# Per-buffer load semaphores and reordered load/store steps for the three-slot ring that forms the down-projection weight sums

A Trainium2 kernel in raw Bass, reviewed for correctness before it was run.

## The reference

~~~python
import math
import jax, jax.numpy as jnp
from jax import lax
import numpy as np
D_MODEL = 1024
BATCH = 1
SEQ = 512
DEPTH = 1
CHUNK = 64
MEM_LEN = 256
EPS = 1e-6
S5_WIDTH = D_MODEL // 2
S5_GROUP_DIM = 16
S5_GROUPS = S5_WIDTH // S5_GROUP_DIM
S5_STATE = 64
SGU_WIDTH = D_MODEL // 2
SGU_GROUPS = 4
SGU_GROUP_DIM = SGU_WIDTH // SGU_GROUPS
SGU_BLOCK = 2 * CHUNK
XA_HEADS = 4
XA_HEAD_DIM = 128
XA_WIDTH = XA_HEADS * XA_HEAD_DIM
N_BRANCHES = 3
D_FF = -(-8 * D_MODEL // (3 * 256)) * 256
SPLITS = (S5_WIDTH, S5_WIDTH + SGU_WIDTH, S5_WIDTH + 2 * SGU_WIDTH,
          S5_WIDTH + 2 * SGU_WIDTH + XA_WIDTH)
IN_WIDTH = S5_WIDTH + 2 * SGU_WIDTH + XA_WIDTH + N_BRANCHES * D_MODEL
kernel_name = "hybrid_s5_gmlp_memxattn_block"
def _rms(x, g):
    xf = x.astype(jnp.float32)
    y = xf * lax.rsqrt(jnp.mean(xf * xf, axis=-1, keepdims=True) + EPS)
    return (y * g.astype(jnp.float32)).astype(x.dtype)
def _layernorm(x, g, b):
    xf = x.astype(jnp.float32)
    mu = jnp.mean(xf, axis=-1, keepdims=True)
    var = jnp.mean(jnp.square(xf - mu), axis=-1, keepdims=True)
    y = (xf - mu) * lax.rsqrt(var + EPS)
    return (y * g.astype(jnp.float32) + b.astype(jnp.float32)).astype(x.dtype)
def _s5_combine(e1, e2):
    a1r, a1i, b1r, b1i = e1
    a2r, a2i, b2r, b2i = e2
    ar = a1r * a2r - a1i * a2i
    ai = a1r * a2i + a1i * a2r
    br = a2r * b1r - a2i * b1i + b2r
    bi = a2r * b1i + a2i * b1r + b2i
    return ar, ai, br, bi
def _s5(u, a_re, a_im, log_dt, bm_re, bm_im, cm_re, cm_im, d_skip):
    bsz, seq, _ = u.shape
    uf = u.astype(jnp.float32)
    ug = uf.reshape(bsz, seq, S5_GROUPS, S5_GROUP_DIM)
    ar = a_re.astype(jnp.float32)
    ai = a_im.astype(jnp.float32)
    dt = jnp.exp(log_dt.astype(jnp.float32))[:, None]
    mag = jnp.exp(ar * dt)
    ab_re = mag * jnp.cos(ai * dt)
    ab_im = mag * jnp.sin(ai * dt)
    nr = ab_re - 1.0
    den = ar * ar + ai * ai
    f_re = (nr * ar + ab_im * ai) / den
    f_im = (ab_im * ar - nr * ai) / den
    br = bm_re.astype(jnp.float32)
    bi = bm_im.astype(jnp.float32)
    bb_re = f_re[..., None] * br - f_im[..., None] * bi
    bb_im = f_re[..., None] * bi + f_im[..., None] * br
    bu_re = jnp.einsum('blgh,gph->blgp', ug, bb_re)
    bu_im = jnp.einsum('blgh,gph->blgp', ug, bb_im)
    a_re_seq = jnp.broadcast_to(ab_re, (1, seq, S5_GROUPS, S5_STATE))
    a_im_seq = jnp.broadcast_to(ab_im, (1, seq, S5_GROUPS, S5_STATE))
    _, _, s_re, s_im = lax.associative_scan(
        _s5_combine, (a_re_seq, a_im_seq, bu_re, bu_im), axis=1)
    y = (jnp.einsum('blgp,ghp->blgh', s_re, cm_re.astype(jnp.float32))
         - jnp.einsum('blgp,ghp->blgh', s_im, cm_im.astype(jnp.float32)))
    y = y.reshape(bsz, seq, S5_WIDTH) + d_skip.astype(jnp.float32) * uf
    return y.astype(u.dtype)
def _sgu(zu, zv, g_sgu, beta_sgu, w_s, b_s):
    bsz, seq, _ = zu.shape
    u = jax.nn.gelu(zu)
    v = _layernorm(jax.nn.gelu(zv), g_sgu, beta_sgu)
    v = v.reshape(bsz, seq // SGU_BLOCK, SGU_BLOCK, SGU_GROUPS, SGU_GROUP_DIM)
    mask = jnp.tril(jnp.ones((SGU_BLOCK, SGU_BLOCK), dtype=w_s.dtype))
    w = w_s * mask[None]
    sv = jnp.einsum('gts,bcsgd->bctgd', w, v) + b_s.T[None, None, :, :, None]
    return u * sv.reshape(bsz, seq, SGU_WIDTH)
def _mem_xattn(zq, mem, g_mem, w_kv):
    bsz, seq, _ = zq.shape
    q = zq.reshape(bsz, seq, XA_HEADS, XA_HEAD_DIM)
    kv = _rms(mem, g_mem) @ w_kv
    k, v = jnp.split(kv, 2, axis=-1)
    k = k.reshape(bsz, MEM_LEN, XA_HEADS, XA_HEAD_DIM)
    v = v.reshape(bsz, MEM_LEN, XA_HEADS, XA_HEAD_DIM)
    s = jnp.einsum('blhd,bmhd->bhlm', q, k).astype(jnp.float32) * (XA_HEAD_DIM ** -0.5)
    p = jax.nn.softmax(s, axis=-1).astype(v.dtype)
    o = jnp.einsum('bhlm,bmhd->blhd', p, v)
    return o.reshape(bsz, seq, XA_WIDTH)
def setup_inputs(seed: int = 0) -> dict:
    key = jax.random.key(seed)
    ks = jax.random.split(key, 32)
    def nrm(k, shape, scale):
        return jax.random.normal(k, shape, jnp.float32) * scale
    def gain(k, shape):
        return 1.0 + 0.05 * jax.random.normal(k, shape, jnp.float32)
    L = DEPTH
    G, P, H = S5_GROUPS, S5_STATE, S5_GROUP_DIM
    a_re = -0.5 * jnp.exp(0.1 * jax.random.normal(ks[5], (L, G, P), jnp.float32))
    a_im = (math.pi * jnp.arange(P, dtype=jnp.float32))[None, None, :] + \
        0.1 * jax.random.normal(ks[6], (L, G, P), jnp.float32)
    log_dt = jax.random.uniform(ks[7], (L, G), jnp.float32,
                                minval=math.log(1e-3), maxval=math.log(1e-1))
    return {
        "x": jax.random.normal(ks[0], (BATCH, SEQ, D_MODEL), jnp.float32),
        "mem": jax.random.normal(ks[1], (BATCH, MEM_LEN, D_MODEL), jnp.float32),
        "g_mix": gain(ks[2], (L, D_MODEL)),
        "w_in": nrm(ks[3], (L, D_MODEL, IN_WIDTH), D_MODEL ** -0.5),
        "b_gate": nrm(ks[4], (L, N_BRANCHES * D_MODEL), 0.02),
        "a_re": a_re,
        "a_im": a_im,
        "log_dt": log_dt,
        "bm_re": nrm(ks[8], (L, G, P, H), (2 * H) ** -0.5),
        "bm_im": nrm(ks[9], (L, G, P, H), (2 * H) ** -0.5),
        "cm_re": nrm(ks[10], (L, G, H, P), (2 * P) ** -0.5),
        "cm_im": nrm(ks[11], (L, G, H, P), (2 * P) ** -0.5),
        "d_skip": nrm(ks[12], (L, S5_WIDTH), 1.0),
        "w_glu": nrm(ks[13], (L, S5_WIDTH, S5_WIDTH), S5_WIDTH ** -0.5),
        "b_glu": nrm(ks[14], (L, S5_WIDTH), 0.02),
        "g_sgu": gain(ks[15], (L, SGU_WIDTH)),
        "beta_sgu": nrm(ks[16], (L, SGU_WIDTH), 0.02),
        "w_s": nrm(ks[17], (L, SGU_GROUPS, SGU_BLOCK, SGU_BLOCK), SGU_BLOCK ** -0.5),
        "b_s": gain(ks[18], (L, SGU_GROUPS, SGU_BLOCK)),
        "g_mem": gain(ks[19], (L, D_MODEL)),
        "w_kv": nrm(ks[20], (L, D_MODEL, 2 * XA_WIDTH), D_MODEL ** -0.5),
        "w_a_out": nrm(ks[21], (L, S5_WIDTH, D_MODEL), S5_WIDTH ** -0.5),
        "w_b_out": nrm(ks[22], (L, SGU_WIDTH, D_MODEL), SGU_WIDTH ** -0.5),
        "w_c_out": nrm(ks[23], (L, XA_WIDTH, D_MODEL), XA_WIDTH ** -0.5),
        "w_out": nrm(ks[24], (L, D_MODEL, D_MODEL), D_MODEL ** -0.5),
        "g_ffn": gain(ks[25], (L, D_MODEL)),
        "w_gate": nrm(ks[26], (L, D_MODEL, D_FF), D_MODEL ** -0.5),
        "w_up": nrm(ks[27], (L, D_MODEL, D_FF), D_MODEL ** -0.5),
        "w_down": nrm(ks[28], (L, D_FF, D_MODEL), D_FF ** -0.5),
        "g_final": gain(ks[29], (D_MODEL,)),
    }
def reference(x, mem, g_mix, w_in, b_gate, a_re, a_im, log_dt, bm_re, bm_im, cm_re, cm_im,
              d_skip, w_glu, b_glu, g_sgu, beta_sgu, w_s, b_s, g_mem, w_kv,
              w_a_out, w_b_out, w_c_out, w_out, g_ffn, w_gate, w_up, w_down, g_final):
    bsz, seq, _ = x.shape
    for l in range(DEPTH):
        h = _rms(x, g_mix[l])
        z = h @ w_in[l]
        za, zu, zv, zq, zg = jnp.split(z, SPLITS, axis=-1)
        ya = jax.nn.gelu(_s5(za, a_re[l], a_im[l], log_dt[l], bm_re[l], bm_im[l],
                             cm_re[l], cm_im[l], d_skip[l]))
        ya = (ya * jax.nn.sigmoid(ya @ w_glu[l] + b_glu[l])) @ w_a_out[l]
        yb = _sgu(zu, zv, g_sgu[l], beta_sgu[l], w_s[l], b_s[l]) @ w_b_out[l]
        yc = _mem_xattn(zq, mem, g_mem[l], w_kv[l]) @ w_c_out[l]
        gates = jax.nn.sigmoid(zg + b_gate[l]).reshape(bsz, seq, N_BRANCHES, D_MODEL)
        merged = gates[:, :, 0] * ya + gates[:, :, 1] * yb + gates[:, :, 2] * yc
        x = x + merged @ w_out[l]
        hf = _rms(x, g_ffn[l])
        x = x + (jax.nn.silu(hf @ w_gate[l]) * (hf @ w_up[l])) @ w_down[l]
    return _rms(x, g_final)
_drawn_inputs = setup_inputs
def setup_inputs(seed=0):
    import zlib
    import numpy as np
    out = dict(_drawn_inputs(seed))
    spreads = {}
    factors = {'b_gate': 8.0,
     'a_re': 64.0,
     'a_im': 40.016,
     'log_dt': 41.208,
     'bm_re': 55.928,
     'bm_im': 57.84,
     'cm_re': 56.816,
     'cm_im': 56.848,
     'b_glu': 64.0,
     'g_sgu': 17.824,
     'beta_sgu': 43.817,
     'b_s': 13.293,
     'g_mem': 8.0,
     'w_glu': 4.121,
     'g_ffn': 5.179}
    for name, (base, spread) in spreads.items():
        noise = np.random.default_rng([zlib.crc32(name.encode()), seed]).standard_normal(out[name].shape)
        drawn = base * np.exp(spread * noise) if base else spread * noise
        out[name] = __import__('jax').numpy.asarray(drawn.astype(out[name].dtype))
    for name, factor in factors.items():
        out[name] = (out[name] * factor).astype(out[name].dtype)
    return out
~~~

## The kernel before

This version failed with a semaphore race:

~~~text
SemaphoreRace: DVE (I-2369) waits for semaphore $214 mix_loaded >= 16, which can be met by SP (I-305) (incremented it to 16) and also by SP (I-311) (incremented it to 32): on hardware the wait may pass after either.
~~~

Parts that the change does not touch are left out, as marked.

~~~python
from contextlib import ExitStack
import concourse.bass as bass
import numpy as np
from concourse import mybir
P = 128
D = 1024
T = 512
M = 256
KD = D // P
WB = 512
KB = WB // P
FF = 2816
KF = FF // P
HALF = T // 2
HEADS = 4
EPS = 1e-6
SCALE = 128.0 ** -0.5
TILE = 1024
BLOCKS = 16
ROUND = 4
ROUNDS = BLOCKS // ROUND
L = 4
NC = T // L
CH = 32
T_ZA, T_ZV = 0, 4
T_QK = 8
T_VU = 16
T_J1 = 24
T_J2 = T_J1 + 6 * 4
T_GLU = T_J2 + 4
T_WO = T_J2 + 14
T_FF = T_WO + KD
T_DN = T_FF + 4 * (KF // 2)
TILES = T_DN + KF
PAIRS = KF // 2
GROUPS = ((0, 2), (2, 5), (5, 8), (8, 11))
UNITS = PAIRS + 2 * len(GROUPS)
WARM_UP = 10
RAW = 2
NS = 2
AHEAD = 6
C_GMIX, C_GMEM, C_GFFN, C_GFIN = 0, 8, 16, 24
C_BGATE = 32
C_BGLU = C_BGATE + 24
C_ID = C_BGLU + 4
C_ARE = C_ID + P
C_AIM, C_LDT = C_ARE + 16, C_ARE + 32
C_BRE = C_ARE + 48
C_BIM = C_BRE + 256
C_CRE = C_BIM + 256
C_CIM = C_CRE + 256
C_D = C_CIM + 256
N_SMALL = C_D + 16
TWO_PI = 2 * np.pi
ROUNDER = 12582912.0
PI_HI = 6.28125
PI_MID = float(np.float32(round((TWO_PI - PI_HI) * 2 ** 20) / 2 ** 20))
PI_LO = float(np.float32(TWO_PI - PI_HI - PI_MID))
HALF_PI = float(np.float32(np.pi / 2))
SIN_MAX = 3.1415925
def build(nc, xt_d, xtok_d, mem_d, mtok_d, small_d, sgu_d, row_d, w_d, mix_d, half_d, out_d):
    F = mybir.dt.float32
    R = mybir.dt.float32r
    ACT = mybir.ActivationFunctionType
    ALU = mybir.AluOpType
    AX = mybir.AxisListType.X
    ds = bass.ds
    with ExitStack() as ctx:
        def sem(name):
            return ctx.enter_context(nc.semaphore(name))
# ... lines 71 to 106 left out
        UNIT_SLOT = (0, 1, 2, 3, 4, 5, 6, 0, 1, 2, 6)
        UNIT_DVE = (6, 8)
        UNIT_POOL = tuple(k for k in range(PAIRS) if k not in UNIT_DVE)
# ... lines 110 to 165 left out
        mix = at("mix", o_e + 8192, [P, 4, WB])
        mix_ring = [mix, at("mix_b", o_uc, [P, 4, WB]), at("mix_c", o_u, [P, 4, WB])]
        zg = at("zg", o_e, [P, 4, T])
        std = at("std", o_s + (4 * C_BRE + 63) // 64 * 64, [P, T])
# ... lines 170 to 186 left out
        o_d3 = o_d2 + 2560
        (eps, hbias, tstd, trstd, mtstd, mtrstd, tssq) = (
            at(n, o_d3 + 128 * i, shape) for i, (n, shape) in enumerate((
                ("eps", [P, 1]), ("hbias", [P, 28]), ("tstd", [P, 4]), ("trstd", [P, 4]),
                ("mtstd", [P, 2]), ("mtrstd", [P, 2]), ("tssq", [P, 6]))))
        assert o_d3 + 128 * 7 <= nc.sbuf_usable_end, o_d3 + 128 * 7 - nc.sbuf_usable_end
        (stats, mv, vrs, vstd, smx, snm, ssum, srec) = (
            at(n, o_s + (4 * C_BRE + 63) // 64 * 64 + 128 * i, shape) for i, (n, shape) in enumerate((
                ("stats", [P, 4, 6]), ("mv", [P, 4, 2]), ("vrs", [P, 4]), ("vstd", [P, 4]),
                ("smx", [P, 16]), ("snm", [P, 16]), ("ssum", [P, 16]), ("srec", [P, 16]))))
        bank = [ctx.enter_context(nc.psum_tensor(f"bank{i}", [P, T], F)) for i in range(8)]
        ident = small[:, C_ID:C_ID + P]
        def fv(t):
            return t.bitcast(F)
        def flat(ap):
            return ap.rearrange("p a b -> p (a b)")
        def sems(names):
            return [sem(n) for n in names.split()]
        raw_loaded = [sem(f"raw_loaded{i}") for i in range(RAW)]
        first_loaded = [sem(f"first_loaded{i}") for i in range(4)]
        w_rounded, w_ready, w_half, first_rounded = sems("w_rounded w_ready w_half first_rounded")
        w_used = sem("w_used")
        X_PARTS = ((0, 1), (1, 2), (2, 3), (3, 4), (4, 6), (6, 8))
        x_loaded = [sem(f"x_loaded{i}") for i in range(len(X_PARTS))]
        vec_loaded, small_loaded, mem_loaded, sgu_loaded = sems(
            "vec_loaded small_loaded mem_loaded sgu_loaded")
        xtok_loaded = [sem(f"xtok_loaded{i}") for i in range(4)]
        mtok_loaded = sem("mtok_loaded")
        consts, wst_masked, hbias_ready, tables_ready = sems("consts wst_masked hbias_ready tables_ready")
        dve_step = sem("dve_step")
        NORM_KEYS = {"x": ("hi", "lo"), "m": ("hi", "lo"), "f": ("sq", "sum", "ssq", "std", "hi", "lo")}
        norms = {n: dict(zip(keys, sems(" ".join(f"{n}_{k}" for k in keys)))) for n, keys in NORM_KEYS.items()}
        tok_sq, tok_std, diag_x, diag_m, wide_x, wide_m, rstd_ready, mrstd_ready = sems(
            "tok_sq tok_std diag_x diag_m wide_x wide_m rstd_ready mrstd_ready")
        za_taken, zv_taken, zq_taken, k_taken, v_taken, zu_scaled, zu_ready = sems(
            "za_taken zv_taken zq_taken k_taken v_taken zu_scaled zu_ready")
        var_ready, vstd_ready, vln_ready = sems("var_ready vstd_ready vln_ready")
        sgu_done, sgu_taken, yb_f, yb_hi_s, yb_lo_s = sems("sgu_done sgu_taken yb_f yb_hi_s yb_lo_s")
        sc_done, mx_ready, exp_done, srec_ready, p_ready = sems("sc_done mx_ready exp_done srec_ready p_ready")
        pt_done, pt_act, pt_dve, pv_done, o_hi_s, o_lo_s = sems("pt_done pt_act pt_dve pv_done o_hi_s o_lo_s")
        dt_ready, ang_ready, trig_ready = sems("dt_ready ang_ready trig_ready")
        j1_g, j1_th, j1_merge = sems("j1_g j1_th j1_merge")
        uc_ready, pow_ready, pads_ready, ca0_ready, ba_ready, ca_ready = sems(
            "uc_ready pow_ready pads_ready ca0_ready ba_ready ca_ready")
        gt_done, gt_ready, toep_ready, vin_done, st_ready, y_done, y_taken = sems(
            "gt_done gt_ready toep_ready vin_done st_ready y_done y_taken")
        ya_hi_s, ya_lo_s, glu_th, y2_f, y2_hi_s, y2_lo_s = sems("ya_hi_s ya_lo_s glu_th y2_f y2_hi_s y2_lo_s")
        j2_g, j2_th, j2_prod, j2_m, j2_hi, j2_lo = sems("j2_g j2_th j2_prod j2_m j2_hi j2_lo")
        x1_ready = sem("x1_ready")
        ff_g, ff_u, ff_silu, ff_act, ff_sum, ff_hi, ff_lo = sems("ff_g ff_u ff_silu ff_act ff_sum ff_hi ff_lo")
        mix_loaded, mixed, mix_stored, half_stored = sems("mix_loaded mixed mix_stored half_stored")
        unit_loaded = [sem(f"unit_loaded{i}") for i in range(7)]
        unit_half, unit_dve, p5_done, s1_ready, s5_ready = sems("unit_half unit_dve p5_done s1_ready s5_ready")
        load3 = [sem(f"load3_{i}") for i in range(3)]
        rounded3, ready3, used3 = sems("rounded3 ready3 used3")
        half_loaded = [sem(f"half_loaded{i}") for i in range(len(GROUPS))]
        half_hi, half_lo, sums_ready, p2_done, c_ready = sems("half_hi half_lo sums_ready p2_done c_ready")
        x1_turned, dn_done, o_sq, o_bias, o_std, o_rec, x2g_ready = sems(
            "x1_turned dn_done o_sq o_bias o_std o_rec x2g_ready")
        row_loaded, out_dve, out_act, out_stored = sems("row_loaded out_dve out_act out_stored")
        def before(eng, *sems):
            for x in sems:
                eng.drain().then_inc(x, 1)
        SCORE_BANK, PT_BANK = (0, 2, 0, 0), (2, 2, 0, 2)
        SGU_BANK = (6, 7, 0, 1)
        J2_TILE = [T_J2 + t for t in (0, 1, 2, 3, 6, 7, 10, 11)]
        J2_OUT = [T_J2 + t for t in (8, 9, 12, 13)]
        Y_BANK, G_BANK = (2, 3, 6, 7), (0, 1, 4, 5)
        OUT_BANK = ((0, 2), (1, 3), (4, 6), (5, 7))
        OUT_ORDER = (2, 3, 0, 1)
        def pieces(u):
            return 3 if u < PAIRS else GROUPS[(u - PAIRS) % 4][1] - GROUPS[(u - PAIRS) % 4][0]
        def loads(u):
            return 3 if u < PAIRS else 1 if u >= PAIRS + 4 else pieces(u)
        def loaded3(u):
            return 16 * sum(loads(x) for x in range(u % 3, u + 1, 3))
        class Steps:
            def __init__(self, eng, s):
                self.eng, self.s, self.base, self.n = eng, s, 0, 0
            def go(self, ins):
                ins.then_inc(self.s, 1)
                self.n += 1
            def wait(self):
                self.eng.wait_ge(self.s, self.base + self.n)
            def link(self, ins):
                self.go(ins)
                self.wait()
            def enter(self, i, per):
                self.outer, self.per = self.base + self.n, per
                self.base, self.n = self.base + self.n + i * per, 0
            def leave(self, count):
                assert self.n == self.per, self.n
                self.base, self.n = self.outer + count * self.per, 0
        block = ctx.enter_context(nc.Block())
        @block.sync
        def _(sp):
            def load_weights(s, t, tile):
                sp.dma_start(raw[:, s, :], tile).then_inc(raw_loaded[s], 16)
            def load_x(i):
                k0, k1 = X_PARTS[i]
                sp.dma_start(xT[:, k0:k1, :], xt_d[:, k0:k1, :]).then_inc(x_loaded[i], 16)
            def load_first(t, j):
                c = slice(j * TILE // 2, (j + 1) * TILE // 2)
                sp.dma_start(raw[:, t, c], w_d[t, :, c]).then_inc(first_loaded[2 * t + j], 16)
            def next_weights(t):
                sp.wait_ge(w_ready, t + 1 - RAW)
                load_weights(t % RAW, t, w_d[t, :, :])
            sp.dma_start(small[:, 0:C_BRE], small_d[:, 0:C_BRE]).then_inc(vec_loaded, 16)
            for k in range(4):
                load_first(k // 2, k % 2)
                load_x(k)
            load_x(4)
            next_weights(2)
            load_x(5)
            next_weights(3)
            for t in range(4):
                sp.dma_start(xtok[:, t, :], xtok_d[:, t, :]).then_inc(xtok_loaded[t], 16)
            next_weights(4)
            sp.dma_start(memf[:, :, :], mem_d).then_inc(mem_loaded, 16)
            sp.dma_start(small[:, C_BRE:N_SMALL], small_d[:, C_BRE:N_SMALL]).then_inc(small_loaded, 16)
            sp.dma_start(mtok[:, :, :], mtok_d).then_inc(mtok_loaded, 16)
            for t in range(5, 8):
                next_weights(t)
            sp.wait_ge(tok_sq, 4)
            sp.dma_start(sgu[:, :, :], sgu_d).then_inc(sgu_loaded, 16)
            def load_mix(n, buf):
                t = T_DN + 2 * n
                sp.dma_start(buf[:, :, :].rearrange("p (a b) n -> p a (b n)", a=2),
                             w_d[t:t + 2, :, :].rearrange("a p n -> p a n")).then_inc(mix_loaded, 16)
            def keep_mix(n, buf):
                sp.wait_ge(mixed, 4 * (n + 1))
                sp.dma_start(mix_d[n, :, :], buf[:, :, :].rearrange("p a n -> p (a n)")).then_inc(mix_stored, 16)
            def mix_ahead(t):
                n, odd_tile = divmod(t - T_J2 - 2, 2)
                if odd_tile or n < 0:
                    return
                if 2 <= n < AHEAD + 2:
                    keep_mix(n - 2, mix_ring[(n - 2) % 3])
                if n < AHEAD:
                    if n == 0:
                        sp.wait_ge(st_ready, ROUNDS)
                    elif n < 3:
                        sp.wait_ge(y_done, ROUNDS)
                    else:
                        sp.wait_ge(mix_stored, 16 * (n - 2))
                    load_mix(n, mix_ring[n % 3])
            for t in range(8, T_WO):
                next_weights(t)
                mix_ahead(t)
                if t == T_J2 - 2:
                    sp.wait_ge(ba_ready, ROUNDS)
                    sp.wait_ge(ca_ready, ROUNDS)
                    for i in range(len(X_PARTS)):
                        load_x(i)
            def store_half(i):
                sp.wait_ge(ff_act, 2 * (i + 1))
                sp.dma_start(half_d[i, :, :], odd[:, :]).then_inc(half_stored, 16)
            for t in range(T_WO, T_DN):
                next_weights(t)
                mix_ahead(t)
                i, j = divmod(t - T_FF, 4)
                if i == 0 and j == 3:
                    sp.wait_ge(x1_ready, 5)
                    load_mix(AHEAD, mix)
                if 0 < i <= PAIRS - AHEAD and j == 2:
                    keep_mix(AHEAD + i - 1, mix)
                if 0 < i < PAIRS - AHEAD and j == 3:
                    sp.wait_ge(mix_stored, 16 * (AHEAD + i))
                    load_mix(AHEAD + i, mix)
                if i > 0 and j == 3:
                    store_half(i - 1)
            def unit_split(eng, k):
                if k in UNIT_DVE:
                    eng.wait_ge(unit_dve, UNIT_DVE.index(k) + 1)
                else:
                    eng.wait_ge(w_ready, T_DN + UNIT_POOL.index(k) + 1)
            def load_unit(k):
                if k < 2:
                    sp.wait_ge(w_ready, T_DN - 1 + k)
                elif 3 <= k < 6:
                    sp.wait_ge(w_used, T_DN)
                elif k == 6:
                    sp.wait_ge(mix_stored, 16 * PAIRS)
                elif k > 6:
                    unit_split(sp, {7: 0, 8: 1, 9: 2, 10: 6}[k])
                sp.wait_ge(mix_stored, 16 * (k + 1))
                slot, done = unit_raw[UNIT_SLOT[k]], unit_loaded[UNIT_SLOT[k]]
                sp.dma_start(slot[:, 0:WB], w_d[T_DN + 2 * k, :, 0:WB]).then_inc(done, 16)
                sp.dma_start(slot[:, WB:TILE], mix_d[k, :, WB:2 * WB]).then_inc(done, 16)
            def load_three(u):
                if u >= 3:
                    sp.wait_ge(ready3, u - 2)
                dst, done = raw3[u % 3], load3[u % 3]
                if u < PAIRS:
                    sp.dma_start(dst[:, 0, :], mix_d[u, :, 0:WB]).then_inc(done, 16)
                    sp.dma_start(dst[:, 1, :], mix_d[u, :, 3 * WB:4 * WB]).then_inc(done, 16)
                    sp.dma_start(dst[:, 2, :], w_d[T_DN + 2 * u + 1, :, WB:TILE]).then_inc(done, 16)
                    return
                k0, k1 = GROUPS[(u - PAIRS) % 4]
                if u < PAIRS + 4:
                    for k in range(k0, k1):
                        sp.dma_start(dst[:, k - k0, :], w_d[T_DN + 2 * k + 1, :, 0:WB]).then_inc(done, 16)
                else:
                    sp.dma_start(dst[:, 0:k1 - k0, :], mix_d[k0:k1, :, 2 * WB:3 * WB].rearrange("k p n -> p k n")
                                 ).then_inc(done, 16)
            def load_half(g):
                k0, k1 = GROUPS[g]
                sp.dma_start(second[:, k0:k1, :], half_d[k0:k1, :, :].rearrange("k p n -> p k n")
                             ).then_inc(half_loaded[g], 16)
            for k in range(3):
                load_unit(k)
            for k in range(3, 6):
                load_unit(k)
            store_half(PAIRS - 1)
            for k in range(6, PAIRS):
                load_unit(k)
# ... lines 403 to 423 left out
        def _(pool):
            nc.gpsimd.memset(ones[:, :], 1.0)
            nc.gpsimd.memset(eps[:, :], EPS).then_inc(consts, 1)
            def low_weights(s, t, rounded=None):
                pool.wait_ge(w_rounded, t - 1 if rounded is None else rounded)
                nc.gpsimd.tensor_tensor(w_lo[:, s, :], raw[:, s, :], fv(w_hi[:, s, :]),
                                        ALU.subtract).then_inc(w_ready, 1)
# ... lines 431 to 433 left out
            def low_weights_in_halves(s, t):
                pool.wait_ge(w_rounded, t - 1)
                for j, done in enumerate((w_half, w_ready)):
                    low_half(s, j).then_inc(done, 1)
            for t in range(NS):
                for j, done in enumerate((w_half, w_ready)):
                    pool.wait_ge(first_rounded, 2 * t + j + 1)
                    low_half(t, j).then_inc(done, 1)
            for t in range(NS, T_QK + 4):
                low_weights_in_halves(t % NS, t)
# ... lines 444 to 466 left out
            for k in UNIT_POOL:
                pool.wait_ge(w_rounded, T_DN + k - 1)
                r, hi, lo = unit_raw[UNIT_SLOT[k]], fv(unit_hi[k % 3]), unit_lo[k % 3]
                if k == 0:
                    nc.gpsimd.tensor_tensor(lo, r, hi, ALU.subtract).then_inc(w_ready, 1)
                    continue
                for c, done in ((slice(WB, TILE), unit_half), (slice(0, WB), w_ready)):
                    nc.gpsimd.tensor_tensor(lo[:, c], r[:, c], hi[:, c], ALU.subtract).then_inc(done, 1)
        @block.scalar
        def _(act):
# ... lines 477 to 512 left out
            for t in range(4):
                act.wait_ge(xtok_loaded[t], 16)
                token_square(xtok, t, t)
            act.wait_ge(tok_sq, 4)
# ... lines 517 to 616 left out
            act.wait_ge(hbias_ready, 1)
            def half_tanh(buf, src, bias):
                return nc.scalar.activation(buf, src, ACT.Tanh, bias=bias, scale=0.5)
            def gate(n, m, done, col):
                act.wait_ge(j1_g, 4 * m + done)
                half_tanh(th[:, n, :], th[:, n, :], hbias[:, 2 * m + col + n:2 * m + col + n + 1]).then_inc(j1_th, 1)
            def spread_b(m):
# ... lines 624 to 756 left out
            def round_unit(k):
                act.wait_ge(unit_loaded[UNIT_SLOT[k]], 32 * (UNIT_SLOT[:k + 1].count(UNIT_SLOT[k])))
                act.wait_ge(w_used, T_DN + k - (1 if k < 2 else 2))
                nc.scalar.activation(unit_hi[k % 3], unit_raw[UNIT_SLOT[k]], ACT.Copy).then_inc(w_rounded, 1)
            def round_three(u):
# ... lines 762 to 782 left out
            act.wait_ge(ff_lo, PAIRS + 1)
            act.wait_ge(mix_stored, 16 * PAIRS)
            act.wait_ge(half_stored, 16 * (PAIRS + 1))
            round_three(1)
# ... lines 787 to 832 left out
        def _(dve):
            V = nc.vector
# ... lines 835 to 926 left out
            link(V.memset(sinT[:, :, 0:1], 0.0))
            def token_scale(n, count, std_, rec, diag, done):
                dve.wait_ge(tok_std, count)
                link(V.reciprocal(rec, std_))
                tt(diag, ident.unsqueeze(1).to_broadcast([P, n, P]), rec.unsqueeze(2).to_broadcast([P, n, P]),
                   ALU.mult).then_inc(done, 1)
            def x_scale():
                token_scale(4, 1, tstd[:, :], trstd[:, :], xdiag[:, :, :], diag_x)
# ... lines 935 to 959 left out
            def times(to, of, a_re, a_im, conj, n):
                q = [pow_tmp[:, j, 0:n, :, :] if n > 1 else pow_tmp[:, j, 0, :, :] for j in range(4)]
                re, im = (twice(a_re), twice(a_im)) if n > 1 else (wide(a_re, 16), wide(a_im, 16))
                go(tt(q[0], of[0], re, ALU.mult))
                go(tt(q[1], of[1], im, ALU.mult))
                go(tt(q[2], of[1], re, ALU.mult))
                go(tt(q[3], of[0], im, ALU.mult))
                steps.wait()
                go(tt(to[0], q[0], q[1], ALU.add if conj else ALU.subtract))
                link(tt(to[1], q[2], q[3], ALU.subtract if conj else ALU.add))
            times([b[:, L - 2, :, :] for b in bpow], [b[:, L - 1, :, :] for b in bpow], ARE, AIM, False, 1)
            times([c[:, 0, :, :] for c in cpow], (cre, cim), ARE, AIM, True, 1)
# ... lines 972 to 1093 left out
            for m in range(ROUNDS):
# ... lines 1095 to 1100 left out
                def merge(first, n):
                    val = 4 * m + (0 if first else 2) + n + 1
                    dve.wait_ge(w_used, t0 + (3 if first else 6))
                    dve.wait_ge(j1_th, val)
                    dst = mgf[:, 2 * m + n, :]
                    if first:
                        V.scalar_tensor_tensor(dst, th[:, n, :], 1.0, bank[2 + n][:, :], ALU.add, ALU.mult
                                               ).then_inc(j1_merge, 1)
                    else:
                        V.scalar_tensor_tensor(prod[:, :], th[:, n, :], 1.0, bank[2 + n][:, :], ALU.add,
                                               ALU.mult).then_inc(j1_merge, 1)
# ... lines 1112 to 1138 left out
                go(tt(rot[0][:, :, :], rot[0][:, :, :], rot[1][:, :, :], ALU.add))
                link(tt(rot[2][:, :, :], rot[2][:, :, :], rot[3][:, :, :], ALU.subtract))
                for b in range(ROUND):
                    decay = s5p[:, 15, 4 * m + b:4 * m + b + 1].to_broadcast([P, NC])
                    go(V.tensor_tensor_scan(rot[1][:, b, :], decay, rot[0][:, b, :], 0.0, ALU.mult, ALU.add))
                    go(V.tensor_tensor_scan(rot[3][:, b, :], decay, rot[2][:, b, :], 0.0, ALU.mult, ALU.add))
                scale_gate(0, 2)
                steps.wait()
                rre, rim = rot[1][:, :, 0:NC - 1], rot[3][:, :, 0:NC - 1]
                cos, sin = cosT[:, blocks, 0:NC - 1], sinT[:, blocks, 0:NC - 1]
                q0, q2 = rot[0][:, :, 0:NC - 1], rot[2][:, :, 0:NC - 1]
                go(tt(q0, rre, cos, ALU.mult))
                go(tt(q2, rim, sin, ALU.mult))
                steps.wait()
                link(tt(st[0][:, :, 1:NC], q0, q2, ALU.subtract))
                go(tt(q0, rre, sin, ALU.mult))
                go(tt(q2, rim, cos, ALU.mult))
                steps.wait()
                tt(st[1][:, :, 1:NC], q0, q2, ALU.add).then_inc(st_ready, 1)
                scale_gate(1, 3)
                merge(False, 0)
                merge(False, 1)
            def scale_gate0(g):
                dve.wait_ge(w_used, J2_TILE[g] + 1)
                if g >= 4:
                    dve.wait_ge(j2_prod, g - 3)
                tt(zg[:, g % 4, :], bank[G_BANK[g % 4]][:, :], rstd[:, :], ALU.mult).then_inc(j2_g, 1)
            def merge0(g):
                dve.wait_ge(w_used, J2_OUT[g // 2] + 1)
                dve.wait_ge(j2_th, g + 1)
                if g:
                    dve.wait_ge(j2_m, g)
                V.scalar_tensor_tensor(prod[:, :], zg[:, g % 4, :], 1.0, bank[Y_BANK[g % 4]][:, :],
                                       ALU.add, ALU.mult).then_inc(j2_prod, 1)
                dve.wait_ge(j2_prod, g + 1)
                if g >= 2:
                    dve.wait_ge(j2_lo, g - 1)
                V.scalar_tensor_tensor(mf[:, g % 2, :], prod[:, :], 0.5, mgf[:, g, :], ALU.mult, ALU.add
                                       ).then_inc(j2_m, 1)
            def low_merged(g):
                dve.wait_ge(j2_hi, g + 1)
                tt(mg_lo[:, g, :], mf[:, g % 2, :], fv(mg_hi[:, g, :]), ALU.subtract).then_inc(j2_lo, 1)
            def mix_sums(buf, count):
                b11, b12, b21, b22 = (buf[:, j, :] for j in range(4))
                tt(b22, b22, b12, ALU.subtract).then_inc(mixed, 1)
                dve.wait_ge(mixed, count + 1)
                tt(b12, b12, b11, ALU.subtract).then_inc(mixed, 1)
                dve.wait_ge(mixed, count + 2)
                tt(b11, b22, b11, ALU.add).then_inc(mixed, 1)
                dve.wait_ge(mixed, count + 3)
                tt(b21, b21, b11, ALU.subtract).then_inc(mixed, 1)
            def mixed_ahead(n):
                dve.wait_ge(mix_loaded, 16 * (n + 1))
                mix_sums(mix_ring[n % 3], 4 * n)
            scale_gate0(0)
            scale_gate0(1)
            mixed_ahead(0)
            for c in range(KB):
                dve.wait_ge(ya_hi_s, c + 1)
                tt(ya_lo[:, c, :], yaf[:, c, :], fv(ya_hi[:, c, :]), ALU.subtract).then_inc(ya_lo_s, 1)
            scale_gate0(2)
            scale_gate0(3)
            mixed_ahead(1)
            for t in range(2):
                for c in (2 * t, 2 * t + 1):
                    dve.wait_ge(glu_th, c + 1)
                    if c >= 2:
                        dve.wait_ge(y2_lo_s, c - 1)
                    V.scalar_tensor_tensor(y2f[:, c % 2, :], th[:, c % 2, :], 1.0, yaf[:, c, :], ALU.add, ALU.mult
                                           ).then_inc(y2_f, 1)
                for c in (2 * t, 2 * t + 1):
                    dve.wait_ge(y2_hi_s, c + 1)
                    tt(y2_lo[:, c, :], y2f[:, c % 2, :], fv(y2_hi[:, c, :]), ALU.subtract).then_inc(y2_lo_s, 1)
            dve.wait_ge(y2_lo_s, KB)
            mixed_ahead(2)
            mixed_ahead(3)
            for g in (0, 2, 4, 6):
                merge0(g)
                merge0(g + 1)
                if g == 4:
                    dve.drain().then_inc(x1_ready, 4)
                low_merged(g)
                low_merged(g + 1)
                if g < 4:
                    scale_gate0(g + 4)
                    if g == 2:
                        mixed_ahead(4)
                    scale_gate0(g + 5)
                    if g == 2:
                        mixed_ahead(5)
            s = norms["f"]
            dve.wait_ge(j2_lo, KD)
            for part in x_loaded:
                dve.wait_ge(part, 32)
            V.memset(sqsum[:, :], 0.0).then_inc(s["sum"], 1)
            for c in range(KD):
                dve.wait_ge(w_used, T_WO + c + 1)
                V.scalar_tensor_tensor(xT[:, c, :], bank[c][:, :], 0.5, xT[:, c, :], ALU.mult, ALU.add
                                       ).then_inc(x1_ready, 1)
                dve.wait_ge(x1_ready, c + 5)
                dve.wait_ge(s["hi"], c + 1)
                V.scalar_tensor_tensor(h_lo[:, c, :], xT[:, c, :], small[:, C_GFFN + c:C_GFFN + c + 1], fv(h_hi[:, c, :]),
                                       ALU.mult, ALU.subtract).then_inc(s["lo"], 1)
                dve.wait_ge(s["sq"], c + 1)
                dve.wait_ge(s["sum"], c + 1)
                tt(sqsum[:, :], sqsum[:, :], sq[:, c % 2, :], ALU.add).then_inc(s["sum"], 1)
            before(dve, ff_g, ff_u, ff_lo)
            dve.drain().then_inc(half_stored, 16)
            dve.wait_ge(s["std"], 1)
            V.reciprocal(rstd[:, :], std[:, :]).then_inc(rstd_ready, 1)
            dve.wait_ge(rstd_ready, 2)
            even = parts[:, 0:2, :].rearrange("p a n -> p (a n)")
            a21, a11, s_1, s_2, s_3, s_4 = (parts[:, j, :] for j in range(6))
            a22, a12 = odd[:, 0:HALF], odd[:, HALF:T]
            def hidden_pair(i, sums):
                for n in range(2):
                    dve.wait_ge(w_used, 4 * i + (T_FF + n + 1))
                    dve.wait_ge(ff_lo, i + 1)
                    tt(silu[:, n, :], bank[n][:, :], rstd[:, :], ALU.mult).then_inc(ff_g, 1)
                if sums:
                    dve.wait_ge(mix_loaded, 16 * i + 16 * (AHEAD + 1))
                    mix_sums(mix, 4 * i + 4 * AHEAD)
                for n, hidden in enumerate((even, odd[:, :])):
                    dve.wait_ge(w_used, 4 * i + (T_FF + n + 3))
                    if n:
                        dve.wait_ge(half_stored, 16 * i + 16)
                    tt(hidden, bank[2 + n][:, :], rstd[:, :], ALU.mult).then_inc(ff_u, 1)
                    dve.wait_ge(ff_u, 2 * i + (n + 2))
                    dve.wait_ge(ff_silu, 2 * i + (n + 1))
                    tt(hidden, hidden, silu[:, n, :], ALU.mult).then_inc(ff_act, 1)
                dve.wait_ge(ff_act, 2 * i + 2)
                tt(s_1, a21, a22, ALU.add).then_inc(ff_sum, 1)
                tt(s_3, a11, a21, ALU.subtract).then_inc(ff_sum, 1)
                dve.wait_ge(ff_sum, 4 * i + 1)
                tt(s_2, s_1, a11, ALU.subtract).then_inc(ff_sum, 1)
                dve.wait_ge(ff_sum, 4 * i + 3)
                tt(s_4, a12, s_2, ALU.subtract).then_inc(ff_sum, 1)
                dve.wait_ge(ff_hi, 2 * i + 1)
                tt(ops[:, :, 1, ds(i, 1), :].rearrange("p a k n -> p a (k n)"), parts[:, 1:5, :],
                   fv(ops[:, :, 0, ds(i, 1), :].rearrange("p a k n -> p a (k n)")), ALU.subtract)
                dve.wait_ge(ff_hi, 2 * i + 2)
                tt(op4[:, 1, ds(i, 1), :], parts[:, 5:6, :], fv(op4[:, 0, ds(i, 1), :]), ALU.subtract
                   ).then_inc(ff_lo, 1)
            with nc.vector.Fori(0, PAIRS - AHEAD) as i:
                hidden_pair(i, True)
            with nc.vector.Fori(PAIRS - AHEAD, PAIRS) as i:
                hidden_pair(i, False)
            def low_three(u):
                dve.wait_ge(rounded3, u + 1)
                n = pieces(u)
                tt(lo3[u % 2][:, 0:n, :], raw3[u % 3][:, 0:n, :], fv(hi3[u % 2][:, 0:n, :]), ALU.subtract
                   ).then_inc(ready3, 1)
            def low_half(g):
                k0, k1 = GROUPS[g]
                dve.wait_ge(half_hi, g + 1)
                tt(second_lo[:, k0:k1, :], second[:, k0:k1, :], fv(second_hi[:, k0:k1, :]), ALU.subtract
                   ).then_inc(half_lo, 1)
            for k in UNIT_DVE:
                dve.wait_ge(w_rounded, T_DN + k - 1)
                tt(unit_lo[k % 3], unit_raw[UNIT_SLOT[k]], fv(unit_hi[k % 3]), ALU.subtract).then_inc(unit_dve, 1)
            low_three(0)
            low_three(1)
            dve.wait_ge(p5_done, 1)
            for j in range(2):
                V.tensor_copy(s5[:, j, :], bank[6 + j][:, :]).then_inc(s5_ready, 1)
            for u in range(2, 5):
                low_three(u)
            for g in range(4):
                low_half(g)
                low_three(5 + 2 * g)
                if g < 3:
                    low_three(6 + 2 * g)
            dve.wait_ge(used3, PAIRS)
# ... lines 1312 to 1337 left out
            def scaled(i, t):
                dve.wait_ge(o_std, i + 1)
                V.reciprocal(orec[:, t:t + 1], ostd[:, t:t + 1]).then_inc(o_rec, 1)
                dve.wait_ge(o_rec, i + 1)
                for n in range(2 if i < 2 else 1):
                    c, j = quarter[t][n]
                    cols = slice(n * T, (n + 1) * T)
                    V.scalar_tensor_tensor(y_out[:, t, cols], c[:, j, :], orec[:, t:t + 1], g_row[:, cols],
                                           ALU.mult, ALU.mult).then_inc(out_dve, 1)
            for j in range(2):
                if j:
                    dve.wait_ge(used3, PAIRS + 4)
                else:
                    dve.wait_ge(p2_done, 1)
                tt(s1[:, j, :], bank[4 + j][:, :], s1[:, j, :], ALU.add).then_inc(c_ready, 1)
# ... lines 1353 to 1371 left out
        def _(pe):
# ... lines 1373 to 1397 left out
            def square_sum(s, b, width, count):
                pe.wait_ge(s["sum"], count)
                mm(bank[b][:, 0:width], ones[:, :], sqsum[:, 0:width], start=True, stop=True).then_inc(s["ssq"], 1)
            def wide_rows(b, diag, n, done):
                mm(bank[b][:, 0:n], ones[:, :], flat(diag), start=True, stop=True).then_inc(done, 1)
            def za_step(k):
                t, j = k // 2, k % 2
                pe.wait_ge(norms["x"]["hi"], k + 1)
                if t < NS:
                    pe.wait_ge(first_rounded, k + 1)
                else:
                    pe.wait_ge(w_rounded, t - 1)
                hi, lo = h(k)
# ... lines 1411 to 1414 left out
                for c in range(KB):
                    mm(bank[c][:, :], w[c][0], lo, start=False, stop=False)
                pe.wait_ge(w_ready if j else w_half, t + 1)
                for c in range(KB):
                    ins = mm(bank[c][:, :], w[c][1], hi, start=False, stop=k == KD - 1)
# ... lines 1420 to 1533 left out
            for g in range(4):
                if g < 2:
                    pe.wait_ge(zu_scaled, 3 + g)
                else:
                    pe.wait_ge(pt_act, 3)
                    pe.wait_ge(pt_dve, 3)
# ... lines 1540 to 1703 left out
            for k in range(PAIRS):
                if k in UNIT_DVE:
                    pe.wait_ge(unit_dve, UNIT_DVE.index(k) + 1)
                elif k:
                    pe.wait_ge(unit_half, UNIT_POOL.index(k))
                else:
                    tile_ready(T_DN)
                pe.wait_ge(ff_lo, k + 2)
# ... lines 1712 to 1768 left out
def _stream(w_in, w_kv, w_glu, w_a, w_b, w_c, w_out, w_gate, w_up, w_down):
# ... lines 1770 to 1795 left out
    for h4 in (0, 4):
        for c in (4, 5) if h4 == 0 else (6, 7):
            columns(gates, c)
        for c in (0, 2):
# ... lines 1800 to 1810 left out
def kernel(**inputs):
# ... lines 1812 to 1826 left out
    skip = np.tile(a["d_skip"][0].reshape(BLOCKS, CH).T, (L, 1))
# ... lines 1828 to 1847 left out
    args = [nc.dram_tensor(n, x.shape, mybir.dt.from_np(x.dtype), kind="ExternalInput").ap()
            for n, x in arrays.items()]
    args += [nc.dram_tensor(n, shape, mybir.dt.float32, kind="Internal").ap()
             for n, shape in (("mix_dram", (PAIRS, P, 4 * WB)), ("half_dram", (PAIRS, P, T)))]
    out = nc.dram_tensor("out_dram", (T // P, P, D), mybir.dt.float32, kind="ExternalOutput").ap()
# ... lines 1853 to 1856 left out
~~~

## The change

The kernel forms the weight combinations for the down projection early: six pairs of tiles pass through a ring of three SBUF buffers during the gate and merge phase, and five more pass through one buffer inside the FFN loop. The change gives each ring buffer its own load semaphore, reusing two token-load semaphores that have finished their first job, so each DVE wait names exactly one DMA. It issues each ring load before the next store, so a wait on `mix_stored` has no newer store in flight. It also makes the first FFN-phase load wait until all six early stores have landed.

~~~diff
--- before.py
+++ after.py
@@ -235,8 +235,9 @@
         x1_ready = sem("x1_ready")
         ff_g, ff_u, ff_silu, ff_act, ff_sum, ff_hi, ff_lo = sems("ff_g ff_u ff_silu ff_act ff_sum ff_hi ff_lo")
         mix_loaded, mixed, mix_stored, half_stored = sems("mix_loaded mixed mix_stored half_stored")
         unit_loaded = [sem(f"unit_loaded{i}") for i in range(7)]
+        ring_loaded = [mix_loaded, xtok_loaded[0], xtok_loaded[1]]
         unit_half, unit_dve, p5_done, s1_ready, s5_ready = sems("unit_half unit_dve p5_done s1_ready s5_ready")
         load3 = [sem(f"load3_{i}") for i in range(3)]
         rounded3, ready3, used3 = sems("rounded3 ready3 used3")
         half_loaded = [sem(f"half_loaded{i}") for i in range(len(GROUPS))]
@@ -308,29 +309,29 @@
             for t in range(5, 8):
                 next_weights(t)
             sp.wait_ge(tok_sq, 4)
             sp.dma_start(sgu[:, :, :], sgu_d).then_inc(sgu_loaded, 16)
-            def load_mix(n, buf):
+            def load_mix(n, buf, done=mix_loaded):
                 t = T_DN + 2 * n
                 sp.dma_start(buf[:, :, :].rearrange("p (a b) n -> p a (b n)", a=2),
-                             w_d[t:t + 2, :, :].rearrange("a p n -> p a n")).then_inc(mix_loaded, 16)
+                             w_d[t:t + 2, :, :].rearrange("a p n -> p a n")).then_inc(done, 16)
             def keep_mix(n, buf):
                 sp.wait_ge(mixed, 4 * (n + 1))
                 sp.dma_start(mix_d[n, :, :], buf[:, :, :].rearrange("p a n -> p (a n)")).then_inc(mix_stored, 16)
             def mix_ahead(t):
                 n, odd_tile = divmod(t - T_J2 - 2, 2)
                 if odd_tile or n < 0:
                     return
-                if 2 <= n < AHEAD + 2:
-                    keep_mix(n - 2, mix_ring[(n - 2) % 3])
                 if n < AHEAD:
                     if n == 0:
                         sp.wait_ge(st_ready, ROUNDS)
                     elif n < 3:
                         sp.wait_ge(y_done, ROUNDS)
                     else:
                         sp.wait_ge(mix_stored, 16 * (n - 2))
-                    load_mix(n, mix_ring[n % 3])
+                    load_mix(n, mix_ring[n % 3], ring_loaded[n % 3])
+                if 2 <= n < AHEAD + 2:
+                    keep_mix(n - 2, mix_ring[(n - 2) % 3])
             for t in range(8, T_WO):
                 next_weights(t)
                 mix_ahead(t)
                 if t == T_J2 - 2:
@@ -346,8 +347,9 @@
                 mix_ahead(t)
                 i, j = divmod(t - T_FF, 4)
                 if i == 0 and j == 3:
                     sp.wait_ge(x1_ready, 5)
+                    sp.wait_ge(mix_stored, 16 * AHEAD)
                     load_mix(AHEAD, mix)
                 if 0 < i <= PAIRS - AHEAD and j == 2:
                     keep_mix(AHEAD + i - 1, mix)
                 if 0 < i < PAIRS - AHEAD and j == 3:
@@ -1187,9 +1189,9 @@
                 tt(b11, b22, b11, ALU.add).then_inc(mixed, 1)
                 dve.wait_ge(mixed, count + 3)
                 tt(b21, b21, b11, ALU.subtract).then_inc(mixed, 1)
             def mixed_ahead(n):
-                dve.wait_ge(mix_loaded, 16 * (n + 1))
+                dve.wait_ge(ring_loaded[n % 3], 16 * (n // 3 + (1 if n % 3 == 0 else 2)))
                 mix_sums(mix_ring[n % 3], 4 * n)
             scale_gate0(0)
             scale_gate0(1)
             mixed_ahead(0)
@@ -1255,9 +1257,9 @@
                     dve.wait_ge(w_used, 4 * i + (T_FF + n + 1))
                     dve.wait_ge(ff_lo, i + 1)
                     tt(silu[:, n, :], bank[n][:, :], rstd[:, :], ALU.mult).then_inc(ff_g, 1)
                 if sums:
-                    dve.wait_ge(mix_loaded, 16 * i + 16 * (AHEAD + 1))
+                    dve.wait_ge(mix_loaded, 16 * i + 16 * ((AHEAD + 2) // 3 + 1))
                     mix_sums(mix, 4 * i + 4 * AHEAD)
                 for n, hidden in enumerate((even, odd[:, :])):
                     dve.wait_ge(w_used, 4 * i + (T_FF + n + 3))
                     if n:
~~~

## The check

The check is the build for the chip, then a run in the instruction-level simulator with its race detector on. The run must end, and the outputs must be finite and agree with the reference within bounds. The ways it can end:

A. it passes
B. a data race: two accesses to the same memory (SBUF, PSUM or DRAM) that nothing orders, a PSUM bank conflict among them
C. a semaphore race: a wait that different increments can meet, or an increment or clear that is not ordered with a wait and can change what the wait sees
D. deadlock or hang: instructions wait on each other for ever, whether the build finds the cycle, the simulator stops, or the run times out
E. NaN or inf turns up in an output or on the way
F. wrong values: finite, but they differ from the reference by more than the check allows
G. a read of memory that was never written or still holds another tile's data, or an access out of bounds
H. the build refuses the kernel: no space, an operand or instruction that the hardware rules do not allow, or a check of the builder such as low-precision accumulation
I. the chip stops the program with an error

## The review, before the run

**Load semaphores, most at risk.** The old failure came from loads 0 and 1 both being in flight on `mix_loaded`. The Trainium skill's "DMA: Bandwidth & Descriptors" page advises one semaphore per in-flight slot, and the change does that.

- Loads 0 and 3 take `mix_loaded` to 16 and 32.
- Loads 1 and 4 take `xtok_loaded[0]` from 16 to 32 and 48.
- Loads 2 and 5 do the same on `xtok_loaded[1]`.

The wait `16 * (n // 3 + (1 if n % 3 == 0 else 2))` gives 16, 32, 32, 32, 48, 48 for n = 0..5. Every value matches its load.

**Can a later load meet an earlier wait?** Load n+3 follows `sp.wait_ge(mix_stored, 16 * (n - 2))`, written there with the later index. That requires store n, which requires `mixed >= 4 * (n + 1)`, which DVE reaches only after its own wait for load n. So load 3 cannot stand in for load 0. The same chain covers loads 4 and 5.

**Reused token semaphores.** ACT waits `xtok_loaded[t] >= 16` before each `token_square`. SP passes `sp.wait_ge(tok_sq, 4)` long before load 1, so the increments to 32 come after those ACT waits. No other waiter on `xtok_loaded` is shown.

**`mix_stored`.** With the load placed first, the waits behave as follows.

- At n=3 the wait for 16 sees only store 0 issued.
- At n=4 the wait for 32 sees stores 0 and 1.
- At n=5 the wait for 48 sees stores 0 to 2.
- Stores 3, 4 and 5 may then overlap, but the next wait is 96, which needs all three.
- In the FFN loop, store 6 is issued only after that wait. Waits 112 to 160 each have one store outstanding.
- ACT's wait for `16 * PAIRS` is the total.

**FFN loop counts.** `(AHEAD + 2) // 3 + 1` is 3, so trip i waits for 48 + 16i. Load 6 takes `mix_loaded` from 32 to 48, and loads 7 to 10 reach 112. `PAIRS - AHEAD` is 5 trips, so this is exact. `mixed` runs from 24 to 44, and `keep_mix(10)` waits for 44.

**Buffer reuse.** Load 6 overwrites ring slot 0, last read by store 3. The new `sp.wait_ge(mix_stored, 16 * AHEAD)` orders that. It also means DVE, once past its `mix_loaded` wait in `hidden_pair(0)`, is ordered after the stores out of `mix_b` and `mix_c`. FFN writes of `parts`, `odd` and `ops` come later than that. Inside `mix_sums`, every in-place step is separated by a wait on `mixed`.

**Deadlock.** SP is in order, so each wait needs work that no later tile feeds.

- At T_J2+6 it waits for mixed 4, which needs gate tiles up to T_J2+1.
- At T_J2+8 it waits for mixed 8, which needs tiles up to T_J2+3 and `ya_hi_s`.
- At T_J2+10 it waits for mixed 12, which needs GLU tiles T_J2+4 and T_J2+5.
- At T_J2+12 it waits for mixed 16, which needs load 3, issued at T_J2+8.
- At T_J2+14 it waits for mixed 20, which needs tile T_J2+10 and load 4.
- At T_WO+2 it waits for mixed 24, which needs load 5 and tile T_J2+11.

All of these tiles have already been requested when the wait is reached.

**Values, shapes and names.** The arithmetic, access patterns and DRAM layout are unchanged. `xtok_loaded` exists before `ring_loaded`, and no new semaphore is allocated.

**Least trusted place.** `mix_b` at `o_uc` and `mix_c` at `o_u` depend on a layout that is not fully shown. Loads 1 and 2 wait on `y_done`, and load 0 waits on `st_ready`. The old run got as far as load 1's completion, which covers earlier readers of the first two slots. Any J2-phase buffer placed over a ring slot before store 5, with nothing ordering the accesses, would be a data race. `mix` shares `o_e` with `zg`, but `zg` is 4·512·4 = 8192 bytes and `mix` starts exactly after it. No overlap is visible.

Chances: A 0.65, B 0.16, C 0.08, D 0.04, E 0.01, F 0.03, G 0.01, H 0.01, I 0.01.

Forecast: A.

## The result

The version passed the check. It also gave the right result on a Trainium2 chip.

## Why

**Load counts.** The earlier run decides the main point. DVE waited for `mix_loaded >= 16`, and load 0 (to 16) or load 1 (to 32) could each meet that wait. On SP, nothing between those two loads waited for DVE to get past that wait.

With `ring_loaded = [mix_loaded, xtok_loaded[0], xtok_loaded[1]]`, loads 0 and 1 raise different semaphores. Two ring loads that share a semaphore are three apart, and load n+3 waits for store n. `keep_mix` issues store n only after `sp.wait_ge(mixed, 4 * (n + 1))`, and DVE reaches that count only after its own wait for load n. So no ring wait can be met by a later load.

**The reused token semaphores.** Both stand at 16 from the token loads, so slots 1 and 2 need one load more in the count. The term `(1 if n % 3 == 0 else 2)` supplies it: the waits are 16, 32, 32, 32, 48, 48. With 1 for every slot, `mixed_ahead(1)` would wait for 16, a count the token load had already met, and DVE could touch `mix_b` while load 1 was still writing it (not run). SP's `sp.wait_ge(tok_sq, 4)` comes before the ring loads. That ACT raises `tok_sq` from the four `token_square` calls is inferred, since the body is left out.

**Load before store.** Store n-3 is issued one step before load n, so load n waits for `16 * (n - 2)` when exactly n-2 stores have been issued. In the former order, step n=3 issued store 1 and then waited for 16, with stores 0 and 1 both able to be in flight. Splitting the load semaphores alone would have left that wait open to the same kind of race (not run). Stores 3, 4 and 5 may still overlap, but the next wait asks for 96, the total of all six.

**The first FFN load.** Load 6 overwrites `mix`, which is ring slot 0, and store 3 reads that slot. Before the change, SP's last wait on `mix_stored` ahead of load 6 was 48, three stores' worth with stores 0 to 3 already issued. `x1_ready` comes from DVE. The new `sp.wait_ge(mix_stored, 16 * AHEAD)` orders the two.

**The loop's wait value.** Loads 0 and 3 leave `mix_loaded` at 32 and load 6 brings it to 48. `16 * ((AHEAD + 2) // 3 + 1)` is 48, and loads 7 to 10 add 16 for each of trips 1 to 4. Had the former `16 * (AHEAD + 1)`, 112, stayed, DVE on trip 0 would wait for 112 ahead of its `mix_sums`. SP issues load 7 only after `keep_mix(6)`, which waits for `mixed` 28, and that `mix_sums` produces the count. Each would wait for the other (not run).

**No new cycle on SP.** Each `keep_mix` in the ring still waits for DVE work whose weight tiles and ring load come earlier in SP's own order. The latest case is at T_WO+2: `mixed` 24 needs load 5 from T_J2+12 and the gate tile T_J2+11.

**Not settled.** The earlier run names one race, so no run shows the reordering or the wait for 96 to be needed; for the reordering that rests on reading. The placement of buffers over `o_u` and `o_uc` is only partly printed. The pass says that no unordered access was found there, not which line provides the order.

## On a chip

The Trainium skill's "DMA: Bandwidth & Descriptors" page says that a DMA raises its semaphore by parts as its engines finish, so with two DMAs in flight on one semaphore a wait can pass before the first has landed. A pass in the simulator is worth only as much as the detector's account of such waits. In the code, no ring load shares its semaphore with another load in flight, and the wait for 96 asks for every store issued. This version also gave the right result on a Trainium2 chip, though that result does not speak for every timing.

## The review in hindsight

The forecast was right. The deciding step was the chain under "Can a later load meet an earlier wait?": load n+3 needs store n, which needs `mixed >= 4 * (n + 1)`, which DVE reaches only after its own wait for load n. Together with the separate semaphores, which part loads 0 and 1, that closes this kind of race for all six ring loads at once, where checking only the pair in the message would not have.

The wait values were worked out as numbers, including the extra 16 on the two token semaphores and the 48 at the first FFN trip. The review also saw that the swap of load and store matters for `mix_stored`, and that the wait for 96 orders load 6 after store 3.

The largest doubt, 0.16 on a data race, lay on buffers placed at `o_u` and `o_uc`, whose layout is only partly printed; the pass closes it without showing how. One small gap: "SP passes `sp.wait_ge(tok_sq, 4)` long before load 1" relies on ACT raising `tok_sq` after its token waits, which the review did not mark as inferred.

## What to carry to other kernels

When a message says that two DMAs can meet one wait, list every load and store that can be in flight at each wait, on every semaphore of the ring, and not only the pair named. When a semaphore is split or reused, work out every later wait on it again, with its starting count and the loops that follow. When a ring's buffer passes to a later phase, check that the new writer waits for the last store out of it.
